# A change to a kernel

A Trainium2 kernel in raw Bass. Each change is traced through the code before it is run; then its result is given, and at the end why.

## The inputs

From the reference program:

~~~python
D_MODEL = 1024
BATCH = 1
SEQ = 1024
DEPTH = 1
DEC_BATCH = 1
DEC_SEQ = 64
PAST_LEN = 512
CHUNK = 64
Q_BLOCK = 128
H_FOX = 8
HD_FOX = 64
D_FOX = H_FOX * HD_FOX
D_CONV = 512
CONV_WIDTH = 31
CONV_STATE = CONV_WIDTH - 1
H_MEM = 4
HD_MEM = 128
D_MEM = H_MEM * HD_MEM
N_MEM = 256
N_BRANCH = 3
PEER_HEADS = 8
PEER_NKEYS = 128
PEER_N = PEER_NKEYS * PEER_NKEYS
PEER_DK = 256
PEER_TOPK = 16
PEER_TOK_BLOCK = 128
EPS = 1e-6
OFF_Q = 0
OFF_K = OFF_Q + D_FOX
OFF_V = OFF_K + D_FOX
OFF_F = OFF_V + D_FOX
OFF_GLU = OFF_F + H_FOX
OFF_MQ = OFF_GLU + 2 * D_CONV
OFF_G = OFF_MQ + D_MEM
IN_COLS = OFF_G + N_BRANCH * D_MODEL
kernel_name = 'fox_conformer_memory_peer_stream_step'
_drawn_inputs = setup_inputs
def setup_inputs(seed: int = 0) -> dict:
    key = jax.random.key(seed)
    ks = iter(jax.random.split(key, 40))
    def nrm(shape, scale):
        return jax.random.normal(next(ks), shape, jnp.float32) * scale
    def gain(shape):
        return 1.0 + nrm(shape, 0.05)
    L = DEPTH
    return {
        'x_prompt': nrm((BATCH, SEQ, D_MODEL), 1.0),
        'x_sample': nrm((DEC_BATCH, DEC_SEQ, D_MODEL), 1.0),
        'mem_prompt': nrm((BATCH, N_MEM, D_MODEL), 1.0),
        'cache_fox_k': nrm((L, DEC_BATCH, PAST_LEN, H_FOX, HD_FOX), 1.0),
        'cache_fox_v': nrm((L, DEC_BATCH, PAST_LEN, H_FOX, HD_FOX), 1.0),
        'cache_fox_logf': jax.nn.log_sigmoid(2.5 + nrm((L, DEC_BATCH, PAST_LEN, H_FOX), 0.5)),
        'cache_conv': nrm((L, DEC_BATCH, CONV_STATE, D_CONV), 0.5),
        'cache_mem_k': nrm((L, DEC_BATCH, N_MEM, H_MEM, HD_MEM), 1.0),
        'cache_mem_v': nrm((L, DEC_BATCH, N_MEM, H_MEM, HD_MEM), 1.0),
        'norm1_w': gain((L, D_MODEL)),
        'w_in': nrm((L, D_MODEL, IN_COLS), D_MODEL ** -0.5),
        'b_forget': 2.5 + nrm((L, H_FOX), 0.5),
        'fox_q_norm': gain((L, HD_FOX)),
        'fox_k_norm': gain((L, HD_FOX)),
        'w_fox_o': nrm((L, D_FOX, D_MODEL), D_FOX ** -0.5),
        'w_dw': nrm((L, CONV_WIDTH, D_CONV), CONV_WIDTH ** -0.5),
        'b_dw': nrm((L, D_CONV), 0.02),
        'conv_ln_w': gain((L, D_CONV)),
        'conv_ln_b': nrm((L, D_CONV), 0.02),
        'w_conv_o': nrm((L, D_CONV, D_MODEL), D_CONV ** -0.5),
        'mem_norm_w': gain((L, D_MODEL)),
        'w_mem_kv': nrm((L, D_MODEL, 2 * D_MEM), D_MODEL ** -0.5),
        'mem_q_norm': gain((L, HD_MEM)),
        'mem_k_norm': gain((L, HD_MEM)),
        'w_mem_o': nrm((L, D_MEM, D_MODEL), D_MEM ** -0.5),
        'w_out': nrm((L, D_MODEL, D_MODEL), D_MODEL ** -0.5),
        'norm2_w': gain((L, D_MODEL)),
        'peer_w_q': nrm((L, D_MODEL, PEER_HEADS * PEER_DK), D_MODEL ** -0.5),
        'peer_keys1': nrm((L, PEER_HEADS, PEER_NKEYS, PEER_DK // 2), (PEER_DK // 2) ** -0.5),
        'peer_keys2': nrm((L, PEER_HEADS, PEER_NKEYS, PEER_DK // 2), (PEER_DK // 2) ** -0.5),
        'peer_u': nrm((L, PEER_N, D_MODEL), D_MODEL ** -0.5),
        'peer_v': nrm((L, PEER_N, D_MODEL), 0.3),
    }
def setup_inputs(seed=0):
    import zlib
    import numpy as np
    out = dict(_drawn_inputs(seed))
    spreads = {}
    factors = {'cache_fox_logf': 21.532,
     'fox_q_norm': 4.113,
     'b_dw': 2.803,
     'conv_ln_b': 4.258,
     'mem_q_norm': 7.335}
    for name, (base, spread) in spreads.items():
        noise = np.random.default_rng([zlib.crc32(name.encode()), seed]).standard_normal(out[name].shape)
        drawn = base * np.exp(spread * noise) if base else spread * noise
        out[name] = __import__('jax').numpy.asarray(drawn.astype(out[name].dtype))
    for name, factor in factors.items():
        out[name] = (out[name] * factor).astype(out[name].dtype)
    return out
~~~

## The kernel

This version passes the check below. Parts that the changes do not touch are left out, as marked.

~~~python
from contextlib import ExitStack
import concourse.bass as bass
from concourse import mybir
F32 = mybir.dt.float32
U32 = mybir.dt.uint32
ALU = mybir.AluOpType
ACT = mybir.ActivationFunctionType
AX = mybir.AxisListType.X
P = 128
D = 1024
KC = D // P
SEQ = 1024
NT = SEQ // P
SAM = 64
SAMPLE = NT
PAST = 512
TOK = SEQ + P
HF, DF = 8, 64
HM, DM = 4, 128
NMEM = 256
DC = 512
CT = DC // P
CW = 31
HIST = CW - 1
NH, NK, TOPK = 8, 128, 16
NSLOT = NH * TOPK
EPS = 1e-6
MASKED = -1e30
LOWEST = -3.4e38
C_GLU = 3 * HF * DF + HF
C_MQ = C_GLU + 2 * DC
C_G = C_MQ + HM * DM
GATES = 3 * D
S0 = 1
BANK = 512
CONV_OUT = SEQ + HIST + SAM
class Tile:
    def __init__(self, u, b, sample=False, last=False):
        self.u, self.b, self.sample, self.last = u, b, sample, last
        self.n = 2 * u + b
# ... lines 41 to 45 left out
def all_tiles(eng, emit):
# ... lines 47 to 50 left out
    end = Tile(NT // 2 - 1, 1)
    end.before_sample = True
# ... lines 53 to 59 left out
class Chain:
    def __init__(self, eng, sem):
        self.eng, self.sem, self.n = eng, sem, 0
        self.taken = 0
    def step(self, ins):
        ins.then_inc(self.sem, 1)
        self.n = self.n + 1
        self.taken += 1
        return ins
# ... lines 69 to 73 left out
class Phase:
    def __init__(self, nc, tag):
        self.nc, self.tag, self.started = nc, tag, []
        self.stack = ExitStack()
# ... lines 78 to 82 left out
    def sb(self, name, shape, dt=F32):
        return self.stack.enter_context(self.nc.sbuf_tensor(f"{self.tag}_{name}", shape, dt))
    def banks(self, name, n):
        return self.stack.enter_context(self.nc.psum_tensor(f"{self.tag}_{name}_ps", [P, n, BANK], F32))
    def sem(self, name, start=S0):
        sem = self.nc.alloc_semaphore(name=f"{self.tag}_{name}")
        if start:
            self.started.append(sem)
        return sem
    def start(self):
        engines = (self.nc.sync, self.nc.gpsimd, self.nc.scalar, self.nc.tensor, self.nc.vector)
        for k, sem in enumerate(self.started):
            engines[k % len(engines)].sem_inc(sem, S0)
        self.nc.all_engine_barrier()
    def sems(self, name, n, start=S0):
        return [self.sem(f"{name}{i}", start) for i in range(n)]
V_NORM1, V_MEMNORM, V_LNW, V_LNB, V_BDW, V_ROWS = 0, 8, 16, 20, 24, 28
def constants(nc, io, scr, c):
    with Phase(nc, "const") as p:
        rows = p.sb("vec_rows", [V_ROWS, P])
# ... lines 103 to 105 left out
        loaded, zeroed, made, turned, kept = (p.sem(n) for n in ("c_loaded", "c_zeroed", "c_made", "c_turned", "c_kept"))
# ... lines 107 to 144 left out
class Chunk:
    def __init__(self, name, kind, bank, src, width, head=0, gain=None, rows_out=None, turn=None, turned_out=None):
        self.name, self.kind, self.bank, self.src, self.width = name, kind, bank, src, width
        self.head, self.gain, self.rows_out, self.turn, self.turned_out = head, gain, rows_out, turn, turned_out
def project(nc, c, tag, x_tile, vec0, weights, chunks, tiles, xT_out=None, forget=None, a_cols=None):
    with Phase(nc, tag) as p:
# ... lines 151 to 153 left out
        at = 0
# ... lines 155 to 167 left out
        rows = {ch.name: p.sb(f"rows_{ch.name}", [P, BANK]) for ch in chunks if ch.kind != "forget"}
        stage = {ch.name: p.sb(f"turned_{ch.name}", [ch.turn, BANK // ch.turn, P]) for ch in turns if ch.turned_out}
        pT, pC, pX, pY = p.banks(f"pT", 2), p.banks(f"pC", 3), p.banks(f"pX", 2), p.banks(f"pY", 1)
        s_w = {ch.name: p.sem(f"w_{ch.name}_in_sbuf") for ch in chunks}
        s_gain, s_zero = p.sem("gains_in_sbuf"), p.sem("x_pad_zeroed")
# ... lines 173 to 178 left out
        s_open = p.sem("turn_opened")
# ... lines 180 to 189 left out
        def before(ch):
            line = x_users if ch.turn == DF else y_users
            k = line.index(ch)
            return (line[k - 1], 0) if k else (line[-1], 1)
# ... lines 194 to 197 left out
        with nc.Block() as block:
# ... lines 199 to 233 left out
            def _(act):
# ... lines 235 to 244 left out
                def keep_xT(T):
# ... lines 246 to 249 left out
                    for k in range(KC):
                        ins = act.activation(xT[T.b][:, k, :], pT[:, k // 4, (k % 4) * P:(k % 4 + 1) * P], ACT.Copy,
                                             scale=c.vec[:, vec0 + k:vec0 + k + 1])
# ... lines 253 to 314 left out
            def _(dve):
# ... lines 316 to 321 left out
                def emit(T):
                    n = T.n
                    if not T.last:
                        N = T.next()
# ... lines 326 to 376 left out
def decay(nc, io, scr, c):
    NC = PAST // P
    with Phase(nc, "decay") as p:
# ... lines 380 to 383 left out
        zeros = p.sb("scan_zeros", [HF, TOK])
# ... lines 385 to 398 left out
        abs_, exp_, log_, done = (p.sem(n) for n in ("d_abs", "d_exp", "d_log", "d_logf"))
# ... lines 400 to 492 left out
def gates_and_conv(nc, io, scr, c):
    NG = GATES // BANK
    with Phase(nc, "gates") as p:
# ... lines 496 to 500 left out
        s_w = p.sems("gate_w_in_sbuf", NG)
# ... lines 502 to 565 left out
class Unit:
    def __init__(self, q_at, rows, k_at, keys, values, masked, out_tile):
        self.q_at, self.rows, self.k_at, self.keys = q_at, rows, k_at, keys
        self.values, self.masked, self.out_tile = values, masked, out_tile
        self.groups = [values[i:i + 4] for i in range(0, len(values), 4)]
def attention(nc, c, tag, heads, K, dh, q_cols, k_cols, v_tiles, units, loads, out):
    scale = float(dh) ** -0.5
# ... lines 573 to 575 left out
    with Phase(nc, tag) as p:
# ... lines 577 to 584 left out
        T = p.banks("turned", 2)
# ... lines 586 to 590 left out
        s_open = p.sem("sample_opened")
        n_loads = len(loads(0, 0))
        class At:
            def __init__(self, i, b, m):
                w = b * U + m
                self.b, self.m, self.unit, self.slot, self.before = b, m, units[m], w % 2, U * i + w // 2
                g = b * n_groups + sum(len(u.groups) for u in units[:m])
                self.group = [((g + k) % 2, n_groups * i + (g + k) // 2) for k in range(len(self.unit.groups))]
# ... lines 599 to 607 left out
        with nc.Block() as block:
            @block.tensor
            def _(pe):
# ... lines 611 to 624 left out
                def rest(i, a):
                    u = a.unit
                    pe.wait_ge(s_exp[a.slot], S0 + a.before + 1)
                    for (g, used), tiles in zip(a.group, u.groups):
# ... lines 629 to 631 left out
                        for k, (vt, keys) in enumerate(tiles):
                            at = (vt - u.values[0][0]) * P
# ... lines 634 to 704 left out
            def _(sp):
# ... lines 706 to 709 left out
                def load(i, a):
                    if a.m or a.b:
                        return
                    for b in range(2):
                        sp.wait_ge(s_head[b], S0 + i)
                        for dst, src in loads(2 * i + b, b):
                            buf = {"qT": qT, "kT": kT, "v": v}[dst[0]][b]
                            sp.dma_start(buf[dst[1:]] if len(dst) > 1 else buf[:], src).then_inc(s_in[b], 16)
# ... lines 718 to 732 left out
def memory_attention(nc, io, scr, c):
# ... lines 734 to 739 left out
    attention(nc, c, "mem", HM, DM, DM, SEQ + SAM, 2 * NMEM, 2 * M, units, lambda h, b: [
        (("qT",), scr["mqT"][h, :, 0:SEQ + SAM]), (("kT", every, slice(0, NMEM)), scr["mkT"][0, h]),
        (("kT", every, slice(NMEM, 2 * NMEM)), scr["mkT"][1, h]),
        (("v", every, slice(0, M)), v_p[h]), (("v", every, slice(M, 2 * M)), v_c[h])], scr["mem"])
def merge(nc, io, scr, c):
    BK = DC // P
    with Phase(nc, "merge") as p:
# ... lines 747 to 753 stand in the diff
        yn = p.sb("y_normed", [P, DC])
        turned = {n: p.sb(f"{n}_T", [P, BK, P]) for n in ("fox", "mem", "conv")}
        m, part = p.sb("merged", [P, D]), p.sb("gated_part", [P, D])
        mT = p.sb("merged_T", [P, KC, P])
        x2, h2, junk = p.sb("x2", [P, D]), p.sb("h2", [P, D]), p.sb("junk", [P, D])
# ... lines 759 to 765 stand in the diff
        s_ln, s_std, s_yn = p.sem("ln_step"), p.sem("ln_root"), p.sem("y_normed")
        s_prod, s_used = p.sem("product"), p.sems("product_read", 2)
        s_gate, s_sq, s_root, s_h, s_h2 = (p.sem(n) for n in ("gate_step", "x2_squares", "x2_root", "h2_step", "h2"))
        s_open = p.sem("opened")
        s_rstd, s_x2a = p.sem("ln_scale"), p.sem("x2_first_half")
        s_x2out, s_h2out = p.sem("x2_stored"), p.sem("h2_stored")
# ... lines 772 to 774 left out
        with nc.Block() as block:
            @block.sync
            def _(sp):
                for buf, src in ((fox, scr["fox"][0]), (mem, scr["mem"][0]), (y, y_view[:, :, 0:P]), (gates, scr["gates"][0]), (x, x_p[0])):
                    sp.dma_start(buf[0][:], src).then_inc(s_in[0], 16)
                for n in ("w_fox_o", "w_mem_o", "w_conv_o"):
# ... lines 781 to 789 stand in the diff
                    sp.wait_ge(s_x2[b], S0 + T.u)
                    sp.dma_start(fox[b][0:n, :], scr["fox"][T.n, 0:n, :]).then_inc(s_in[b], 16)
                    sp.dma_start(mem[b][0:n, :], scr["mem"][T.n, 0:n, :]).then_inc(s_in[b], 16)
                    sp.dma_start(y[b][:, :, 0:n], y_view[:, :, SEQ + HIST:] if T.sample else y_view[:, :, bass.ts(T.n, P)])\
                        .then_inc(s_in[b], 16)
                    sp.dma_start(gates[b][0:n, :], scr["gates"][T.n, 0:n, :]).then_inc(s_in[b], 16)
                    sp.dma_start(x[b][0:n, :], io["x_sample"][0] if T.sample else x_p[T.n]).then_inc(s_in[b], 16)
                def emit(T):
                    n = SAM if T.sample else P
                    if not T.last:
                        load(T.next())
                    sp.wait_ge(s_x2[T.b], S0 + T.u + 1)
# ... lines 802 to 811 stand in the diff
                def turn_branches(T):
                    n, N = (SAM if T.sample else P), T.n
                    pe.wait_ge(s_in[T.b], S0 + 16 * n_in * (T.u + 1))
                    pe.wait_ge(s_yn, S0 + N)
                    for j in range(CT):
                        ins = pe.transpose(pY[0:n, 0, j * P:(j + 1) * P], y[T.b][:, j, 0:n], c.ident[:])
                    ins.then_inc(s_y, 1)
                    for src, bank, kept, done in ((fox, pF, s_fk, s_f), (mem, pM, s_mk, s_m)):
# ... lines 820 to 822 left out
                        ins.then_inc(done, 1)
                def emit(T):
# ... lines 825 to 830 left out
                    if isinstance(T.u, int) or T.b == 0:
                        pe.wait_ge(s_w, S0 + 64)
# ... lines 833 to 857 left out
            def _(act):
# ... lines 859 to 867 left out
                def emit(T):
# ... lines 869 to 871 left out
                    for k in range(BK):
                        ins = act.activation(turned["conv"][:, k, 0:n], pN[:, 0, k * P:k * P + n], ACT.Silu,
                                             scale=c.vec[:, V_LNW + k:V_LNW + k + 1], bias=c.vec[:, V_LNB + k:V_LNB + k + 1])
# ... lines 875 to 890 left out
            def _(dve):
# ... lines 892 to 905 left out
                def emit(T):
# ... lines 907 to 909 left out
                    step = 10 * N
                    for br, (g_at, use) in enumerate(((0, 0), (2, 1), (1, 2))):
                        for h in range(2):
                            cols = slice(h * BANK, (h + 1) * BANK)
                            dst = m if br == 0 else part
# ... lines 915 to 918 left out
                            step = step + 1
                            dve.wait_ge(s_gate, S0 + step)
                            dve.sem_inc(s_used[h], 1)
                            if br:
                                dve.tensor_tensor(m[0:n, cols], m[0:n, cols], part[0:n, cols], ALU.add).then_inc(s_gate, 1)
                                step = step + 1
                                dve.wait_ge(s_gate, S0 + step)
                    if not T.last:
                        norm_y(T.next())
                    dve.wait_ge(s_x2out, S0 + 16 * N)
                    for h in range(2):
                        cols = slice(h * BANK, (h + 1) * BANK)
                        dve.wait_ge(s_prod, S0 + 8 * N + 6 + h + 1)
                        ins = dve.tensor_tensor(x2[0:n, cols], pP[0:n, h, :], x[b][0:n, cols], ALU.add)
                        if h:
                            ins.then_inc(s_x2[b], 1)
                            dve.wait_ge(s_x2[b], S0 + T.u + 1)
                        else:
                            ins.then_inc(s_x2a, 1)
                            dve.wait_ge(s_x2a, S0 + N + 1)
                        dve.sem_inc(s_used[h], 1)
                    dve.wait_ge(s_root, S0 + N + 1)
                    dve.reciprocal(inv[0:n, :], root[0:n, :]).then_inc(s_h, 1)
# ... lines 942 to 968 stand in the diff
        top, topi, topf = p.sb("side_top", [P, 2, TOPK]), p.sb("side_idx", [P, 2, TOPK], U32), p.sb("side_idx_f", [P, 2, TOPK])
        cand, crest = p.sb("pairs", [P, TOPK * TOPK]), p.sb("pairs_rest", [P, TOPK * TOPK])
        best, pos = p.sb("best", [P, TOPK]), p.sb("best_pos", [P, TOPK], U32)
        split, splitf = p.sb("pos_split", [P, 2, TOPK], U32), p.sb("pos_split_f", [P, 2, TOPK])
        hot, pick = p.sb("one_hot", [P, 2 * TOPK * TOPK]), p.sb("picked", [P, 2 * TOPK])
        iota = p.sb("iota", [P, TOPK])
# ... lines 975 to 1007 stand in the diff
                for s, name in enumerate(("peer_keys1", "peer_keys2")):
                    sp.dma_start(u[s][:].rearrange("p (h d) -> p h d", h=NH), io[name][0].rearrange("h k d -> k h d")).then_inc(s_keys, 16)
                sp.dma_start(h2n[:], scr["h2"][0]).then_inc(s_h2n, 16)
                for q in range(4):
                    n = NH * 2 * NK // 4
                    sp.dma_start(wq[:, :, q * n:(q + 1) * n], io["peer_w_q"][0, :, q * n:(q + 1) * n].rearrange("(k p) n -> p k n", p=P))\
                      .then_inc(s_w, 16)
                sp.dma_start(x2[:], scr["x2"][0]).then_inc(s_x2, 16)
                with sp.Fori(0, NT) as t:
                    sp.wait_ge(s_hturn, S0 + t + 1)
                    sp.wait_ge(s_hcopy, S0 + t + 1)
                    sp.dma_start(h2n[:], scr["h2"][t + 1]).then_inc(s_h2n, 16)
                    sp.wait_ge(s_init, S0 + t + 1)
                    sp.dma_start(x2[:], scr["x2"][t + 1]).then_inc(s_x2, 16)
                    sp.wait_ge(s_y, S0 + t + 1)
                    sp.dma_start(y_p[t], y[:]).then_inc(s_yout, 16)
                sp.wait_ge(s_y, S0 + NT + 1)
                sp.dma_start(io["y_sample"][0], y[0:SAM, :]).then_inc(s_yout, 16)
                sp.wait_ge(s_yout, S0 + 16 * (NT + 1))
            @block.gpsimd
# ... lines 1028 to 1053 stand in the diff
                    if h == 0:
                        pe.wait_ge(s_keys, S0 + 32)
                    if h >= 2:
                        pe.wait_ge(s_kkeep, S0 + h - 1)
                    for s in range(2):
                        ins = pe.transpose(pH[:, h % 2, s * P:(s + 1) * P], u[s][:, h * P:(h + 1) * P], c.ident[:])
                    ins.then_inc(s_kturn, 1)
# ... lines 1061 to 1112 stand in the diff
                            ins = pe.transpose(pQT[:, 0, s * P:(s + 1) * P], qs[:, s * NK:(s + 1) * NK], c.ident[:])
                        ins.then_inc(s_qt, 1)
                    else:
                        pe.wait_ge(s_qtk, S0 + R + 1)
                        pe.wait_ge(s_done, S0 + R)
                        for s in range(2):
# ... lines 1119 to 1125 stand in the diff
                    act.wait_ge(s_kturn, S0 + h + 1)
# ... lines 1127 to 1139 stand in the diff
                        act.activation(qs[:], pQ[:, 0, 0:2 * NK], ACT.Copy).then_inc(s_qk, 1)
                    elif part == 1:
                        act.wait_ge(s_qt, S0 + R + 1)
                        act.wait_ge(s_sc, S0 + R)
                        act.activation(qT[:], pQT[:, 0, 0:2 * P].rearrange("p (s t) -> p s t", s=2), ACT.Copy).then_inc(s_qtk, 1)
                    else:
# ... lines 1146 to 1187 stand in the diff
                    s.link(dve.tensor_copy(sc[:], pS[:, 0, 0:2 * NK].rearrange("p (s k) -> p s k", s=2)))
                    carry()
                    for i in range(2):
                        s.step(dve.max(top[:, i, 0:8], sc[:, i, :]))
# ... lines 1192 to 1216 left out
                    dve.tensor_scalar(ebias[:], best[:, 0:1], -1.0, None, ALU.mult).then_inc(s_eb, 1)
# ... lines 1218 to 1222 left out
                    s.link(dve.tensor_copy(splitf[:], split[:]))
                    flat = splitf[:].rearrange("p s j -> p (s j)")
                    s.link(dve.tensor_tensor(hot[:].rearrange("p (m a) -> p m a", a=TOPK), flat.unsqueeze(2).broadcast_to([P, 2 * TOPK, TOPK]),
                                             iota[:].unsqueeze(1).broadcast_to([P, 2 * TOPK, TOPK]), ALU.is_equal))
# ... lines 1227 to 1270 stand in the diff
        ("mem_k_prompt", (1, 1, NMEM, HM, DM)), ("mem_v_prompt", (1, 1, NMEM, HM, DM)),
        ("fox_k_sample", (1, 1, SAM, HF, DF)), ("fox_v_sample", (1, 1, SAM, HF, DF)), ("fox_logf_sample", (1, 1, SAM, HF)),
        ("conv_sample", (1, 1, HIST, DC)))
class Constants:
    pass
def build(nc, io, phases=99):
    scr = {name: nc.dram_tensor(f"scr_{name}", shape, F32).ap() for name, shape in (
# ... lines 1278 to 1281 left out
    with ExitStack() as stack:
        c = Constants()
        c.ident = stack.enter_context(nc.sbuf_tensor("identity", [P, P], F32))
        c.vec = stack.enter_context(nc.sbuf_tensor("feature_vectors", [P, V_ROWS], F32))
# ... lines 1286 to 1295 left out
def front(nc, io, scr, c, phases):
    with ExitStack() as stack:
# ... lines 1298 to 1301 left out
        rows = lambda name: io[name].rearrange("l b (t p) h d -> (l b t) p (h d)", p=P)
        mem_k, mem_v = rows("mem_k_prompt"), rows("mem_v_prompt")
        mem_x = io["mem_prompt"][0].rearrange("(t p) d -> t p d", p=P)
        project(nc, c, "memkv", lambda T: mem_x[T.n], V_MEMNORM, io["w_mem_kv"][0], [
            Chunk("mk", "norm", 0, 0, HM * DM, head=DM, gain=io["mem_k_norm"][0], rows_out=lambda T: mem_k[T.n],
                  turn=P, turned_out=lambda T: scr["mkT"][0, :, :, bass.ts(T.n, P)].rearrange("h d t -> d h t")),
# ... lines 1308 to 1344 left out
    arrays, io = {}, {}
# ... lines 1346 to 1348 left out
        io[name] = nc.dram_tensor(f"in_{name}", a.shape, _mybir.dt.from_np(a.dtype), kind="ExternalInput").ap()
    for name, shape in OUTS:
        io[name] = nc.dram_tensor(f"out_{name}", shape, F32, kind="ExternalOutput").ap()
# ... lines 1352 to 1354 left out
~~~

## The check

Each version is built for the chip and then run in the instruction-level simulator with its race detector on. The run must end, and the outputs must be finite and agree with the reference within bounds. A version can fail by a data race, a semaphore race, a deadlock, NaN or inf, wrong values, a read of memory that it has not written, or a refusal by the build. The simulator fills memory that was never written with NaN and refuses most reads of bytes that still belong to an earlier tile.

## Change 1, to the kernel above

~~~diff
--- before.py
+++ after.py
@@ -747,7 +747,6 @@
         w = {n: p.sb(n, [P, BK, D]) for n in ("w_fox_o", "w_mem_o", "w_conv_o")}
         w_out = p.sb("w_out", [P, KC, D])
         gain = p.sb("norm2_gain", [P, D])
-        zeros = p.sb("zeros", [P - SAM, D])
         fox, mem, y, gates, x = ([p.sb(f"{n}{b}", shape) for b in range(2)] for n, shape in (
             ("fox", [P, DC]), ("mem", [P, DC]), ("y", [P, CT, P]), ("gates", [P, GATES]), ("x", [P, D])))
         stats, mv, std, rstd = p.sb("ln_stats", [P, 6]), p.sb("ln_mean_var", [P, 2]), p.sb("ln_std", [P, 1]), p.sb("ln_scale", [P, 1])
@@ -759,7 +758,7 @@
         ss, root, inv = p.sb("x2_sum", [P, 1]), p.sb("x2_root", [P, 1]), p.sb("x2_scale", [P, 1])
         pY, pF, pM, pN = (p.banks(n, 1) for n in ("y_rows", "fox_T", "mem_T", "yn_T"))
         pP, pX = p.banks("products", 2), p.banks("merged_T", 2)
-        s_w, s_gain, s_zero, s_zout = (p.sem(n) for n in ("w_in_sbuf", "gain_in_sbuf", "zeroed", "zeros_stored"))
+        s_w, s_gain = p.sem("w_in_sbuf"), p.sem("gain_in_sbuf")
         s_in, s_x2 = p.sems("tile_in_sbuf", 2), p.sems("x2_done", 2)
         s_y, s_f, s_m, s_ynT, s_mT = (p.sem(n) for n in ("y_turned", "fox_turned", "mem_turned", "yn_turned", "merged_turned"))
         s_fk, s_mk, s_silu, s_mk2 = (p.sem(n) for n in ("foxT_kept", "memT_kept", "silu", "mergedT_kept"))
@@ -781,9 +780,6 @@
                     sp.dma_start(w[n][:], io[n][0].rearrange("(k p) n -> p k n", p=P)).then_inc(s_w, 16)
                 sp.dma_start(w_out[:], io["w_out"][0].rearrange("(k p) n -> p k n", p=P)).then_inc(s_w, 16)
                 sp.dma_start(gain[:], io["norm2_w"][0].partition_broadcast(P)).then_inc(s_gain, 16)
-                sp.wait_ge(s_zero, S0 + 1)
-                for n in ("x2", "h2"):
-                    sp.dma_start(scr[n][SAMPLE, SAM:P, :], zeros[:]).then_inc(s_zout, 16)
                 def load(T):
                     n = SAM if T.sample else P
                     b = T.b
@@ -802,10 +798,12 @@
                     sp.dma_start(scr["x2"][T.n, 0:n, :], x2[0:n, :]).then_inc(s_x2out, 16)
                     sp.wait_ge(s_h2, S0 + T.n + 1)
                     sp.dma_start(scr["h2"][T.n, 0:n, :], h2[0:n, :]).then_inc(s_h2out, 16)
+                    if T.sample:
+                        sp.dma_start(scr["x2"][T.n, n:P, :], x2[0:n, :]).then_inc(s_x2out, 16)
+                        sp.dma_start(scr["h2"][T.n, n:P, :], h2[0:n, :]).then_inc(s_h2out, 16)
                 all_tiles(sp, emit)
-                sp.wait_ge(s_x2out, S0 + 16 * (NT + 1))
-                sp.wait_ge(s_h2out, S0 + 16 * (NT + 1))
-                sp.wait_ge(s_zout, S0 + 32)
+                sp.wait_ge(s_x2out, S0 + 16 * (NT + 2))
+                sp.wait_ge(s_h2out, S0 + 16 * (NT + 2))
             n_in = 5
             @block.tensor
             def _(pe):
@@ -942,27 +940,44 @@
                     dve.wait_ge(s_h, S0 + N + 1)
                     dve.wait_ge(s_h2out, S0 + 16 * N)
                     dve.scalar_tensor_tensor(h2[0:n, :], x2[0:n, :], inv[0:n, 0:1], gain[0:n, :], ALU.mult, ALU.mult).then_inc(s_h2, 1)
-                dve.memset(zeros[:], 0.0).then_inc(s_zero, 1)
                 dve.wait_ge(s_gain, S0 + 16)
                 norm_y(Tile(0, 0))
                 all_tiles(dve, emit)
-RING = 8
+U_RING, V_RING = 8, 16
 ROUND = 2 * TOPK
 GROUP = 4
-GROUPS = ROUND // GROUP
+TURNS = NH // 2
+class Turn:
+    def __init__(self, t, hp):
+        self.sample = t is SAMPLE
+        self.steps = TOPK // 2 if self.sample else TOPK
+        self.number = TURNS * t + hp
+        if self.sample:
+            self.before = ROUND * TURNS * NT + 2 * self.steps * hp
+            self.u_uses = ROUND // U_RING * TURNS * NT + 2 * self.steps // U_RING * hp
+            self.v_uses = ROUND // V_RING * TURNS * NT + 2 * self.steps // V_RING * hp
+            self.groups = ROUND // GROUP * TURNS * NT + 2 * self.steps // GROUP * hp
+        else:
+            B = self.number
+            self.before, self.groups = ROUND * B, ROUND // GROUP * B
+            self.u_uses, self.v_uses = ROUND // U_RING * B, ROUND // V_RING * B
+        self.out = SAM if self.sample else P
+    def done(self, q):
+        return ROUND + self.before + self.steps * (q + 1)
 def experts(nc, io, scr, c):
     with Phase(nc, "peer") as p:
         wq = p.sb("w_q", [P, KC, NH * 2 * NK])
         keysT = p.sb("keys_T", [P, 2 * NH, NK])
-        u = [p.sb(f"u_rows{k}", [P, D]) for k in range(RING)]
-        v = [p.sb(f"v_rows{k}", [P, D]) for k in range(RING)]
+        u = [p.sb(f"u_rows{k}", [P, D]) for k in range(U_RING)]
+        v = [p.sb(f"v_rows{k}", [P, D]) for k in range(V_RING)]
         h2n, h2 = p.sb("h2_next", [P, D]), p.sb("h2", [P, D])
         h2T = p.sb("h2_next_T", [P, KC, P])
         x2, y = p.sb("x2", [P, D]), p.sb("y", [P, D])
-        idx = p.sb("expert_idx", [P, NSLOT], U32)
-        g = p.sb("expert_gate", [P, NSLOT])
-        idx_slot = [p.sb(f"idx_slot{q}", [P, TOPK], U32) for q in range(2)]
-        g_slot, dots, gl, wt = ([p.sb(f"{n}{q}", [P, TOPK]) for q in range(2)] for n in ("gate_slot", "dots", "gelu", "weights"))
+        idx = p.sb("expert_idx", [P, 2, TOPK], U32)
+        g = p.sb("expert_gate", [P, 2, TOPK])
+        twins = p.sb("twin_identity", [P, SAM])
+        twin_idx, twin_g = p.sb("twin_idx", [P, 2, TOPK // 2], U32), p.sb("twin_gate", [P, 2, TOPK // 2])
+        dots, gl, wt = ([p.sb(f"{n}{q}", [P, TOPK]) for q in range(2)] for n in ("dots", "gelu", "weights"))
         diag = [p.sb(f"diag{k}", [P, P]) for k in range(GROUP)]
         qs, qT = p.sb("q", [P, 2 * NK]), p.sb("q_T", [P, 2, P])
         sc, rep = p.sb("side_scores", [P, 2, NK]), p.sb("side_rest", [P, 2, NK])
@@ -975,33 +990,40 @@
         ebias, ex, esum, einv = p.sb("exp_bias", [P, 1]), p.sb("exps", [P, TOPK]), p.sb("exp_sum", [P, 1]), p.sb("exp_scale", [P, 1])
         acc, pQ, pQT, pS, pH = p.banks("acc", 2), p.banks("q", 1), p.banks("q_T", 1), p.banks("scores", 1), p.banks("h2_T", 2)
         s_w, s_keys, s_kturn, s_kkeep, s_iota = (p.sem(n) for n in ("wq_in_sbuf", "keys_in_sbuf", "keys_turned", "keysT_kept", "iota"))
-        s_u, s_v = p.sems("u_gathered", RING, start=0), p.sems("v_gathered", RING, start=0)
+        s_u, s_v = p.sems("u_gathered", U_RING, start=0), p.sems("v_gathered", V_RING, start=0)
         s_dot, s_sum, s_diag = p.sem("dots"), p.sem("sums"), p.sem("diagonals")
         s_gelu, s_wt = p.sem("gelu"), p.sem("weights")
-        s_islot, s_gslot = p.sem("idx_copied"), p.sem("gate_copied")
         s_h2n, s_hcopy, s_hturn, s_hT = (p.sem(n) for n in ("h2_in_sbuf", "h2_copied", "h2_turned", "h2T_kept"))
         s_x2, s_init, s_y, s_yout = (p.sem(n) for n in ("x2_in_sbuf", "sum_started", "y_rows", "y_stored"))
         s_q, s_qk, s_qt, s_qtk, s_sc = (p.sem(n) for n in ("q", "q_kept", "q_turned", "qT_kept", "side_scores"))
         s_route, s_eb, s_ex, s_done = (p.sem(n) for n in ("route_step", "exp_bias", "exps", "routed"))
-        s_open = p.sem("opened")
+        s_twins, s_parted = p.sem("twins"), p.sem("twins_parted")
         s_carry = p.sem("wait_carried")
         s_pcarry = p.sem("pool_wait_carried")
+        ROUTE_AT = (0, 4, 6)
         ROUTE = 26
         y_p = io["y_prompt"][0].rearrange("(t p) d -> t p d", p=P)
-        def tiles(eng, before, turn, after=lambda t: None, route0=None):
-            before(None, 0)
-            with eng.Fori(0, NH // 2) as hp:
-                turn(None, 0, hp, P)
+        def tiles(eng, start, queries, turn, end):
+            queries(0)
+            turn(None, 0, 0)
             with eng.Fori(0, NT) as t:
-                before(t, t + 1)
-                with eng.Fori(0, NH // 2) as hp:
-                    turn(t, t + 1, hp, P)
-                after(t)
-            before(SAMPLE, None)
-            with eng.Fori(0, NH // 2) as hp:
-                turn(SAMPLE, None, hp, SAM)
-            after(SAMPLE)
-        p.start()
+                start(t)
+                with eng.Fori(0, TURNS - 1) as hp:
+                    T = Turn(t, hp)
+                    turn(T, 2 * T.number + 2, 2 * hp + 2)
+                queries(t + 1)
+                T = Turn(t, TURNS - 1)
+                turn(T, 2 * T.number + 2, 0)
+                end(t)
+            start(SAMPLE)
+            with eng.Fori(0, TURNS - 1) as hp:
+                T = Turn(SAMPLE, hp)
+                turn(T, 2 * T.number + 2, 2 * hp + 2)
+            turn(Turn(SAMPLE, TURNS - 1), None, None)
+            end(SAMPLE)
+        nothing = lambda t: None
+        def sample_head(T, q):
+            return 2 * (T.number - TURNS * NT) + q
         with nc.Block() as block:
             @block.sync
             def _(sp):
@@ -1028,26 +1050,24 @@
             def _(pool):
                 pool.iota(iota[:], pattern=[[1, TOPK]], base=0, channel_multiplier=0,
                           allow_small_or_imprecise_dtypes=True).then_inc(s_iota, 1)
-                def turn(t, r, hp, rows):
-                    if t is None:
+                def turn(T, R, head):
+                    if T is None:
                         return
-                    B = t * (NH // 2) + hp
                     for q in range(2):
-                        pool.wait_ge(s_done, S0 + NH * t + 2 * hp + q + 1)
-                        pool.wait_ge(s_dot, S0 + ROUND * B + TOPK * (q + 1))
-                        pool.wait_ge(s_sum, S0 + ROUND * B + TOPK * (q + 1))
-                        pool.tensor_copy(idx_slot[q][:], idx[:, bass.ts(2 * hp + q, TOPK)]).then_inc(s_islot, 1)
-                        pool.wait_ge(s_islot, S0 + 2 * B + q + 1)
-                        for j in range(TOPK):
-                            k = j % RING
-                            at = TOPK * q + j
+                        pool.wait_ge(s_done, S0 + 2 * T.number + q + 1)
+                        if T.sample:
+                            pool.wait_ge(s_parted, S0 + 4 * (sample_head(T, q) + 1))
+                        rows = twin_idx if T.sample else idx
+                        for j in range(T.steps):
+                            at = T.steps * q + j
                             for rows_of, table, ring, used in ((u, "peer_u", s_u, s_dot), (v, "peer_v", s_v, s_sum)):
-                                pool.wait_ge(used, S0 + ROUND * B + ROUND + at - RING + 1)
+                                k = at % len(ring)
+                                pool.wait_ge(used, S0 + ROUND + T.before + at - len(ring) + 1)
                                 pool.sem_inc(s_pcarry, 1)
-                                pool.indirect_dma_start(rows_of[k][0:rows, :], None, io[table][0],
-                                                        bass.IndirectOffsetOnAxis(ap=idx_slot[q][0:rows, j:j + 1], axis=0)).then_inc(ring[k], 16)
+                                pool.indirect_dma_start(rows_of[k][:], None, io[table][0],
+                                                        bass.IndirectOffsetOnAxis(ap=rows[:, q, j:j + 1], axis=0)).then_inc(ring[k], 16)
                 pool.wait_ge(s_kturn, S0 + NH)
-                tiles(pool, lambda t, r: None, turn)
+                tiles(pool, nothing, nothing, turn, nothing)
             @block.tensor
             def _(pe):
                 for h in range(NH):
@@ -1061,52 +1081,29 @@
                 pe.wait_ge(s_kkeep, S0 + NH)
                 pe.wait_ge(s_w, S0 + 64)
                 pe.sem_inc(s_sum, ROUND)
-                def before(t, r):
-                    rows = P if r is not None else SAM
-                    if t is not None:
-                        pe.wait_ge(s_x2, S0 + 16 * (t + 1))
-                        pe.wait_ge(s_y, S0 + t)
-                        for h in range(2):
-                            ins = pe.matmul(acc[0:rows, h, :], c.ident[:, 0:rows], x2[:, h * BANK:(h + 1) * BANK],
-                                            start=True, stop=True)
-                        ins.then_inc(s_init, 1)
-                    if r is not None:
-                        pe.wait_ge(s_h2n, S0 + 16 * (r + 1))
-                        pe.wait_ge(s_hT, S0 + r)
+                def start(t):
+                    rows = SAM if t is SAMPLE else P
+                    pe.wait_ge(s_x2, S0 + 16 * (t + 1))
+                    pe.wait_ge(s_y, S0 + t)
+                    for h in range(2):
+                        ins = pe.matmul(acc[0:rows, h, :], c.ident[:, 0:rows], x2[:, h * BANK:(h + 1) * BANK],
+                                        start=True, stop=True)
+                    ins.then_inc(s_init, 1)
+                def queries(t):
+                    pe.wait_ge(s_h2n, S0 + 16 * (t + 1))
+                    pe.wait_ge(s_hT, S0 + t)
+                    for k in range(KC):
+                        ins = pe.transpose(pH[:, k // 4, (k % 4) * P:(k % 4 + 1) * P], h2n[:, k * P:(k + 1) * P], c.ident[:])
+                    ins.then_inc(s_hturn, 1)
+                    pe.wait_ge(s_hT, S0 + t + 1)
+                def route(R, head, part):
+                    if part == 0:
+                        pe.wait_ge(s_qk, S0 + R)
                         for k in range(KC):
-                            ins = pe.transpose(pH[:, k // 4, (k % 4) * P:(k % 4 + 1) * P], h2n[:, k * P:(k + 1) * P], c.ident[:])
-                        ins.then_inc(s_hturn, 1)
-                def turn(t, r, hp, rows):
-                    for q in range(2):
-                        head = 2 * hp + q
-                        if r is not None:
-                            R = NH * r + head
-                            pe.wait_ge(s_hT, S0 + r + 1)
-                            pe.wait_ge(s_qk, S0 + R)
-                            for k in range(KC):
-                                ins = pe.matmul(pQ[:, 0, 0:2 * NK], h2T[:, k, :], wq[:, k, bass.ts(head, 2 * NK)],
-                                                start=(k == 0), stop=(k == KC - 1))
-                            ins.then_inc(s_q, 1)
-                        if t is None:
-                            route(r, q, head, 0)
-                            route(r, q, head, 1)
-                            continue
-                        B = t * (NH // 2) + hp
-                        for j in range(TOPK):
-                            at = TOPK * q + j
-                            if r is not None and j in (5, 9):
-                                route(r, q, head, j // 9)
-                            pe.wait_ge(s_diag, S0 + ROUND + ROUND * B + at + 1)
-                            pe.wait_ge(s_v[j % RING], 16 * (ROUND // RING * B + 2 * q + j // RING + 1))
-                            if rows < P:
-                                pe.sem_inc(s_open, 1)
-                            for h in range(2):
-                                ins = pe.matmul(acc[0:rows, h, :], diag[j % GROUP][0:rows, 0:rows], v[j % RING][0:rows, h * BANK:(h + 1) * BANK],
-                                                start=False, stop=False, skip_group_check=True)
-                            ins.then_inc(s_sum, 1)
-                def route(r, q, head, part):
-                    R = NH * r + head
-                    if part == 0:
+                            ins = pe.matmul(pQ[:, 0, 0:2 * NK], h2T[:, k, :], wq[:, k, bass.ts(head, 2 * NK)],
+                                            start=(k == 0), stop=(k == KC - 1))
+                        ins.then_inc(s_q, 1)
+                    elif part == 1:
                         pe.wait_ge(s_qk, S0 + R + 1)
                         pe.wait_ge(s_qtk, S0 + R)
                         for s in range(2):
@@ -1119,7 +1116,23 @@
                             ins = pe.matmul(pS[:, 0, s * NK:(s + 1) * NK], qT[:, s, :],
                                             keysT[:, bass.ds(2 * head + s, 1), :].rearrange("p o k -> p (o k)"), start=True, stop=True)
                         ins.then_inc(s_sc, 1)
-                tiles(pe, before, turn)
+                def turn(T, R, head):
+                    for q in range(2):
+                        if T is None:
+                            for part in range(3):
+                                route(R + q, head + q, part)
+                            continue
+                        for j in range(T.steps):
+                            at = T.steps * q + j
+                            if R is not None and j in ROUTE_AT:
+                                route(R + q, head + q, ROUTE_AT.index(j))
+                            pe.wait_ge(s_diag, S0 + ROUND + T.before + at + 1)
+                            pe.wait_ge(s_v[at % V_RING], 16 * (T.v_uses + at // V_RING + 1))
+                            for h in range(2):
+                                ins = pe.matmul(acc[0:T.out, h, :], diag[at % GROUP][:, 0:T.out], v[at % V_RING][:, h * BANK:(h + 1) * BANK],
+                                                start=False, stop=False, skip_group_check=True)
+                            ins.then_inc(s_sum, 1)
+                tiles(pe, start, queries, turn, nothing)
             @block.scalar
             def _(act):
                 for h in range(NH):
@@ -1127,13 +1140,12 @@
                     act.activation(keysT[:, 2 * h:2 * h + 2, :], pH[:, h % 2, 0:2 * P].rearrange("p (s k) -> p s k", s=2), ACT.Copy)\
                        .then_inc(s_kkeep, 1)
                 act.sem_inc(s_diag, ROUND)
-                def before(t, r):
-                    if r is not None:
-                        act.wait_ge(s_hturn, S0 + r + 1)
-                        act.wait_ge(s_q, S0 + NH * r)
-                        act.activation(h2T[:], pH[:].rearrange("p a (k t) -> p (a k) t", t=P), ACT.Copy).then_inc(s_hT, 1)
-                def route(r, head, part):
-                    R = NH * r + head
+                act.wait_ge(s_twins, S0 + 1)
+                def queries(t):
+                    act.wait_ge(s_hturn, S0 + t + 1)
+                    act.wait_ge(s_q, S0 + NH * t)
+                    act.activation(h2T[:], pH[:].rearrange("p a (k t) -> p (a k) t", t=P), ACT.Copy).then_inc(s_hT, 1)
+                def route(R, part):
                     if part == 0:
                         act.wait_ge(s_q, S0 + R + 1)
                         act.wait_ge(s_qt, S0 + R)
@@ -1146,42 +1158,51 @@
                         act.wait_ge(s_eb, S0 + R + 1)
                         act.wait_ge(s_done, S0 + R)
                         act.activation(ex[:], best[:], ACT.Exp, bias=ebias[:, 0:1], accum_out=esum[:]).then_inc(s_ex, 1)
-                def turn(t, r, hp, rows):
+                def turn(T, R, head):
                     for q in range(2):
-                        head = 2 * hp + q
-                        for k in range(TOPK // GROUP):
-                            if t is not None:
-                                B = t * (NH // 2) + hp
-                                at = TOPK * q + GROUP * k
-                                cols = slice(GROUP * k, GROUP * (k + 1))
-                                act.wait_ge(s_dot, S0 + ROUND + ROUND * B + at + GROUP)
-                                act.activation(gl[q][0:rows, cols], dots[q][0:rows, cols], ACT.Gelu).then_inc(s_gelu, 1)
-                                act.wait_ge(s_wt, S0 + GROUPS * B + TOPK // GROUP * q + k + 1)
-                                for j in range(GROUP):
-                                    act.wait_ge(s_sum, S0 + ROUND + ROUND * B + at + j - GROUP + 1)
-                                    act.activation(diag[j][0:rows, 0:rows], c.ident[0:rows, 0:rows], ACT.Copy,
-                                                   scale=wt[q][0:rows, GROUP * k + j:GROUP * k + j + 1]).then_inc(s_diag, 1)
-                            if r is not None and k < 2:
-                                route(r, head, k)
-                        if r is not None:
-                            route(r, head, 2)
-                tiles(act, before, turn)
+                        if T is None:
+                            for part in range(3):
+                                route(R + q, part)
+                            continue
+                        for k in range(T.steps // GROUP):
+                            at = T.steps * q + GROUP * k
+                            cols = slice(GROUP * k, GROUP * (k + 1))
+                            act.wait_ge(s_dot, S0 + ROUND + T.before + at + GROUP)
+                            act.activation(gl[q][:, cols], dots[q][:, cols], ACT.Gelu).then_inc(s_gelu, 1)
+                            act.wait_ge(s_wt, S0 + T.groups + T.steps // GROUP * q + k + 1)
+                            for j in range(GROUP):
+                                act.wait_ge(s_sum, S0 + ROUND + T.before + at + j - GROUP + 1)
+                                eye = twins[:] if T.sample else c.ident[:]
+                                act.activation(diag[j][:, 0:T.out], eye, ACT.Copy,
+                                               scale=wt[q][:, GROUP * k + j:GROUP * k + j + 1]).then_inc(s_diag, 1)
+                            if R is not None and k < 2:
+                                route(R + q, k)
+                        if R is not None:
+                            route(R + q, 2)
+                def end(t):
+                    rows = SAM if t is SAMPLE else P
+                    done = ROUND * TURNS * (t + 1) if t is not SAMPLE else ROUND * TURNS * NT + TOPK * TURNS
+                    act.wait_ge(s_sum, S0 + ROUND + done)
+                    act.wait_ge(s_yout, S0 + 16 * t)
+                    act.activation(y[0:rows, :], acc[0:rows, :, :].rearrange("p a n -> p (a n)"), ACT.Copy).then_inc(s_y, 1)
+                tiles(act, nothing, queries, turn, end)
             @block.vector
             def _(dve):
                 dve.sem_inc(s_dot, ROUND)
                 dve.wait_ge(s_iota, S0 + 1)
-                def before(t, r):
-                    if t is not None:
-                        rows = P if r is not None else SAM
-                        dve.wait_ge(s_dot, S0 + ROUND + ROUND * (NH // 2) * t)
-                        dve.wait_ge(s_h2n, S0 + 16 * (t + 1))
-                        dve.tensor_copy(h2[:], h2n[:]).then_inc(s_hcopy, 1)
-                        dve.wait_ge(s_hcopy, S0 + t + 1)
-                        carry()
+                dve.tensor_tensor(twins[:], c.ident[:, 0:SAM], c.ident[:, SAM:P], ALU.add).then_inc(s_twins, 1)
+                def start(t):
+                    dve.wait_ge(s_dot, S0 + ROUND + ROUND * TURNS * t)
+                    dve.wait_ge(s_h2n, S0 + 16 * (t + 1))
+                    dve.tensor_copy(h2[:], h2n[:]).then_inc(s_hcopy, 1)
+                    if t is SAMPLE:
+                        for q in range(2):
+                            part(q, q)
+                    dve.wait_ge(s_hcopy, S0 + t + 1)
+                    carry()
                 def carry():
                     dve.sem_inc(s_carry, 1)
-                def route(r, head):
-                    R = NH * r + head
+                def route(R, q, former):
                     s = Chain(dve, s_route)
                     s.n = ROUTE * R
                     dve.wait_ge(s_sc, S0 + R + 1)
@@ -1227,44 +1248,44 @@
                     hot4 = hot[:].rearrange("p (s j a) -> p s j a", s=2, a=TOPK)
                     s.link(dve.tensor_tensor(hot4, hot4, topf[:].unsqueeze(2).broadcast_to([P, 2, TOPK, TOPK]), ALU.mult))
                     s.link(dve.tensor_reduce(pick[:], hot[:].rearrange("p (m a) -> p m a", a=TOPK), AX, ALU.add))
-                    if not (isinstance(r, int) and r == 0):
-                        dve.wait_ge(s_islot, S0 + NH * (r - 1) + head + 1)
-                    s.step(dve.scalar_tensor_tensor(idx[:, bass.ts(head, TOPK)], pick[:, 0:TOPK], float(NK), pick[:, TOPK:], ALU.mult, ALU.add))
+                    if former is not None:
+                        dve.wait_ge(s_sum, S0 + former.done(q))
+                    s.step(dve.scalar_tensor_tensor(idx[:, q, :], pick[:, 0:TOPK], float(NK), pick[:, TOPK:], ALU.mult, ALU.add))
                     dve.wait_ge(s_ex, S0 + R + 1)
                     s.link(dve.reciprocal(einv[:], esum[:]))
-                    dve.tensor_scalar(g[:, bass.ts(head, TOPK)], ex[:], einv[:, 0:1], None, ALU.mult).then_inc(s_done, 1)
+                    dve.tensor_scalar(g[:, q, :], ex[:], einv[:, 0:1], None, ALU.mult).then_inc(s_done, 1)
                     assert s.taken == ROUTE, s.taken
-                def turn(t, r, hp, rows):
+                def part(n, q):
+                    dve.wait_ge(s_done, S0 + 2 * TURNS * NT + n + 1)
+                    half = TOPK // 2
+                    for dst, src in ((twin_idx, idx), (twin_g, g)):
+                        dve.tensor_copy(dst[0:SAM, q, :], src[0:SAM, q, 0:half]).then_inc(s_parted, 1)
+                        dve.tensor_copy(dst[SAM:P, q, :], src[SAM:P, q, half:]).then_inc(s_parted, 1)
+                def turn(T, R, head):
                     for q in range(2):
-                        head = 2 * hp + q
-                        if t is not None:
-                            B = t * (NH // 2) + hp
-                            dve.wait_ge(s_done, S0 + NH * t + head + 1)
-                            dve.wait_ge(s_wt, S0 + GROUPS * B)
-                            dve.tensor_copy(g_slot[q][:], g[:, bass.ts(head, TOPK)]).then_inc(s_gslot, 1)
-                            dve.wait_ge(s_diag, S0 + ROUND * B + TOPK * (q + 1))
-                            for j in range(TOPK):
-                                k = j % RING
-                                at = TOPK * q + j
-                                dve.wait_ge(s_u[k], 16 * (ROUND // RING * B + 2 * q + j // RING + 1))
-                                dve.tensor_tensor_reduce(u[k][0:rows, :], u[k][0:rows, :], h2[0:rows, :], 1.0, 0.0, ALU.mult, ALU.add,
-                                                         dots[q][0:rows, j:j + 1]).then_inc(s_dot, 1)
+                        if T is not None:
+                            gates = twin_g if T.sample else g
+                            if T.sample:
+                                dve.wait_ge(s_parted, S0 + 4 * (sample_head(T, q) + 1))
+                            else:
+                                dve.wait_ge(s_done, S0 + 2 * T.number + q + 1)
+                            for j in range(T.steps):
+                                at = T.steps * q + j
+                                k = at % U_RING
+                                dve.wait_ge(s_u[k], 16 * (T.u_uses + at // U_RING + 1))
+                                dve.tensor_tensor_reduce(u[k][:], u[k][:], h2[:], 1.0, 0.0, ALU.mult, ALU.add,
+                                                         dots[q][:, j:j + 1]).then_inc(s_dot, 1)
                                 if j % GROUP == GROUP - 1:
                                     n = j // GROUP
                                     cols = slice(GROUP * n, GROUP * (n + 1))
-                                    dve.wait_ge(s_gelu, S0 + GROUPS * B + TOPK // GROUP * q + n + 1)
-                                    if n == 0:
-                                        dve.wait_ge(s_gslot, S0 + 2 * B + q + 1)
-                                    dve.tensor_tensor(wt[q][0:rows, cols], gl[q][0:rows, cols], g_slot[q][0:rows, cols], ALU.mult)\
-                                       .then_inc(s_wt, 1)
-                        if r is not None:
-                            route(r, head)
-                def after(t):
-                    rows = P if t is not SAMPLE else SAM
-                    dve.wait_ge(s_sum, S0 + ROUND + ROUND * (NH // 2) * (t + 1))
-                    dve.wait_ge(s_yout, S0 + 16 * t)
-                    dve.tensor_copy(y[0:rows, :], acc[0:rows, :, :].rearrange("p a n -> p (a n)")).then_inc(s_y, 1)
-                tiles(dve, before, turn, after)
+                                    dve.wait_ge(s_gelu, S0 + T.groups + T.steps // GROUP * q + n + 1)
+                                    dve.tensor_tensor(wt[q][:, cols], gl[q][:, cols], gates[:, q, cols], ALU.mult).then_inc(s_wt, 1)
+                        if R is not None:
+                            route(R + q, q, T)
+                            if T is not None and T.sample:
+                                carry()
+                                part(sample_head(T, q) + 2, q)
+                tiles(dve, start, nothing, turn, nothing)
 OUTS = (("y_prompt", (1, SEQ, D)), ("y_sample", (1, SAM, D)),
         ("fox_k_prompt", (1, 1, SEQ, HF, DF)), ("fox_v_prompt", (1, 1, SEQ, HF, DF)), ("fox_logf_prompt", (1, 1, SEQ, HF)),
         ("conv_prompt", (1, 1, HIST, DC)),
~~~

### Trace

1. Hunks in order.
 - `merge`: drops `zeros`, `s_zero`, `s_zout` and their two stores and memset. The sample tile stores `x2[0:n]` and `h2[0:n]` a second time into scratch rows `n:P`, and the final waits become `NT + 2`.
 - Module level: `U_RING, V_RING = 8, 16`, `TURNS`, class `Turn`.
 - `experts` buffers: 8 `u` and 16 `v`; `idx`, `g` become `[P, 2, TOPK]`; `twins`, `twin_idx`, `twin_g` are new; the slot copies are gone.
 - `experts` semaphores: `s_islot`, `s_gslot`, `s_open` go; `s_twins`, `s_parted` come; `tiles` is rewritten; the line `p.start()` is removed, and `nothing` and `sample_head` are added.
 - Pool, tensor, scalar and vector bodies: routing runs one turn ahead, the sample uses 8 steps per head on 128 rows, and the scalar engine now copies `acc` into `y`.

2. Merge. Do the counts of `s_x2out` agree? Tiles 0..7 give 8 stores, the sample two: 10 × 16 = 160 = 16 * (NT + 2). `h2` counts likewise. The last vector wait, `S0 + 16 * N` with N = 8, needs 128 from the eight earlier tiles. Every wait on `s_zero` or `s_zout` visible in the diff goes with its increment. The second store of `x2` comes after the `s_h2` wait, hence after `x2` is complete. Rows 64..127 of scratch are now finite duplicates.

3. Space in `experts`. Large buffers: `wq` 65536, `u` and `v` 98304, `keysT` 8192, `h2n`, `h2`, `h2T`, `x2`, `y` 20480: 192512 bytes per partition. Smaller ones: index, gate, twin and dot tiles 1024, `diag` 2048, `qs`/`qT`/`sc`/`rep` 4096, tops 384, pairs 2048, best and splits 384, `hot` and `pick` 2176, iota and scalars 140, identity and vectors 624: about 12.9 KB. The sum is near 205.4 KB against the 212992 bytes that the Trainium skill's SBUF page leaves after the DMA scratch. Some 7.5 KB remain; constants in left-out lines are not counted.

4. `Turn` numbers. Prompt turn 0: before 0, u_uses 0, v_uses 0. Turn 31: before 992, u_uses 124, v_uses 62. Sample hp = 0: before 1024, u_uses 128, v_uses 64, groups 256. Sample hp = 3: before 1072, u_uses 134, v_uses 67, groups 268. A sample turn has 16 steps, so ring slots wrap evenly at 8 and 16. `end(SAMPLE)` waits for 1024 + 64 = 1088 = 1072 + 16. These agree.

5. Routing ahead. Turn N consumes heads 2N, 2N+1 and routes R = 2N+2, 2N+3. At hp = 3 R is 8t+8, after `queries(t + 1)`. Can idx be overwritten under the gathers? `dve.wait_ge(s_sum, S0 + former.done(q))` demands all sums of that head, hence all its v gathers; the u gathers precede the vector engine's own dots. The same wait covers `wt[q]`, whose `s_diag` wait was removed: a sum needs its diagonal. `dots[q]` is covered by the `s_gelu` waits. The data ordering stands.

6. Cycle inside a turn? Tensor j = 4 needs `s_qk` R+1, given by scalar after group 0; j = 6 needs `s_qtk` R+1, given after group 1, whose diagonals need sums 0..3 only. `s_done` ≥ R comes from the vector's previous route. With 8 steps the places 0, 4, 6 still occur. In terms of relative counts no cycle appears.

7. Twins. `part(0, 0)` and `part(1, 1)` run in `start(SAMPLE)` after `s_done` for heads 64 and 65; later parts follow a route that waited on `s_sum`. Four increments per part match `4 * (sample_head(T, q) + 1)`: 4, 8, 12 and on. `twins` adds two SBUF inputs starting at partition 0, so the vector page's quadrant rule is kept. The K = 128, M = 64 product sums partition p and p + 64 into row p, as intended. Every twin byte is written before its first read.

8. Now the removed `p.start()`. What did it do? `start` runs `engines[k % len(engines)].sem_inc(sem, S0)` over `self.started`, then `self.nc.all_engine_barrier()`. Since `S0 = 1`, each semaphore made with the default start was raised to 1 before use. Is the call moved elsewhere? The added lines between `ROUTE = 26` and `with nc.Block() as block:` hold `tiles`, `nothing` and `sample_head`; none calls it. The remaining hunks do not either, and the unchanged gap between hunks contains the sync engine's body only. Could entering the phase do it? Lines 78 to 82 are left out, but at entry `self.started` is `[]`: all of this phase's semaphores are created afterwards, so an entry hook would have nothing to raise.

9. First trip with a start of 0. Does a fresh semaphore begin at 0? `s_u` and `s_v` use `start=0` and are waited on with plain `16 * (...)`, which relies on that.
 - Tensor: `pe.wait_ge(s_keys, S0 + 32)` needs 33. Sync issues two key loads, each `then_inc(s_keys, 16)`: the final value is 32. No later increment of `s_keys` is printed. Tensor stops at its first wait, before any key transpose.
 - Vector: `dve.wait_ge(s_iota, S0 + 1)` needs 2; the iota gives 1.
 - Pool: `pool.wait_ge(s_kturn, S0 + NH)` needs 9; it stays 0, as tensor is stuck.
 - Scalar: `act.wait_ge(s_kturn, S0 + h + 1)` needs 2 at h = 0; it has 0.
 - Sync: after its loads, `sp.wait_ge(s_hturn, S0 + t + 1)` needs 2; it has 0.
 All five engines stand still.

10. Does the lost barrier allow an earlier fault? The phase's early accesses are the sync loads, the iota and the semaphore increments. The sync engine leaves `merge` only after all its stores have landed, which follow the other engines' last work through `s_h2`. Whether leaving a block adds a barrier is in no printed line. A race there is possible at most, while the hang is certain on every schedule.

11. Weighing. The rings, counts, twin split and move of the `acc` copy hold in relative terms. The missing start offset leaves `s_keys` at 32 against a wait of 33 and `s_iota` at 1 against 2. The forecast is that the run reaches the expert phase and never finishes.

Verdict before the run: it deadlocks (chance of passing: 3 in 100).

### Result

The version deadlocked.

~~~text
DeadlockException: Deadlock detected!
simulate(): machine quiescent with 47 timeline(s) still parked — deadlock:
  core 0 I-6441: parked on SemWait { wait: SyncWait { sync_type: semaphore, id: 136, ant_name: Some("peer_h2_turned"), wait_mode: sem_ge_reg, wait_value: None, wait_reg: Some("SP_tmp_6438") }, receive_overhead_ns: 0 }
  core 0 I-6467: parked on SemWait { wait: SyncWait { sync_type: semaphore, id: 102, ant_name: Some("peer_keys_turned"), wait_mode: sem_ge_imm, wait_value: Some(9), wait_reg: None }, receive_overhead_ns: 8 }
  core 0 I-7718: parked on SemWait { wait: SyncWait { sync_type: semaphore, id: 101, ant_name: Some("peer_keys_in_sbuf"), wait_mode: sem_ge_imm, wait_value: Some(33), wait_reg: None }, receive_overhead_ns: 29 }
~~~

## Trying a fix

Steps 8 and 9 found this fault. The message's `peer_keys_in_sbuf` wait for 33 is tensor's `S0 + 32` against 32, `peer_keys_turned` for 9 is pool's `S0 + NH`, and `peer_h2_turned` is sync's. The repair must restore `p.start()` after the last `p.sem` and before the block.

~~~diff
--- before.py
+++ after.py
@@ -1025,4 +1025,5 @@
         def sample_head(T, q):
             return 2 * (T.number - TURNS * NT) + q
+        p.start()
         with nc.Block() as block:
             @block.sync
~~~

With `p.start()` back, every default semaphore of the phase begins at 1, so the two key loads bring `s_keys` to 33 and the iota brings `s_iota` to 2, and the barrier returns. Ring semaphores keep their start of 0. The risk lies in the rewritten routing, ring and twin code, which never ran behind this hang: a race on `wt`, `y` or a carried wait could still appear. The counts recounted in the trace agree, which favours a pass. Chance of passing: 77 in 100.

The patched version passed the check.

The pass confirms that the restored `p.start()` cures the fault; the patched version was not run on a chip. The call stands where the kernel had it, so it adds no order that the earlier version lacked, and every part of the change is kept. The run tests the twins, rings and routing together and proves none of them alone. No other printed phase lost such a call, so no second place needs mending.

## Why change 1 failed

The deciding rule comes from the code's arithmetic: `Phase.sem` allocates a semaphore and lists it in `started` without raising it, and in the printed lines only `Phase.start` adds the `S0` from which the waits count. In the passing kernel these waits were protected by `p.start()` after `tiles`. A chip would hang too (not run): no further increment of `s_keys` is printed.

The trace in hindsight. The forecast was right. Step 8 decided it by finding the call removed and not added again; step 9 turned that into a wait that its increments cannot reach. The turn numbers of step 4, the 160 of step 2 and the 192512 bytes of step 3 recount correctly.

The message bears out the tensor, pool and sync stalls. The scalar and vector stalls rest on the code, as they are not among the printed entries.

The patched version keeps the twins, rings and routing order, and its pass bears out that the space of step 3 suffices and, in the simulator, for all of them together, that the orders of steps 5, 6 and 7 hold. The possible race of step 10 was not what the check reported, and the restored barrier removes its ground. Steps 3 and 8 met left-out lines, which they named as a limit.

To carry over. When a rewrite replaces a block of helpers just before an engine block, check that set-up calls standing among them, here the `p.start()` that raises each default semaphore by `S0`, survive, and compare the first wait's value with all its increments.
